# A change to a kernel

A Trainium2 kernel in raw Bass. Each change is traced through the code before it is run; then its result is given, and at the end why.

## The inputs

From the reference program:

~~~python
D_MODEL = 1024
BATCH = 1
SEQ = 256
DEPTH = 1
DEC_BATCH = 8
DEC_SEQ = 1
PAST_LEN = 1024
PAGE_SIZE = 128
R_HEADS = 4
R_DK = 128
R_DV = 256
R_CHUNK = 128
A_HEADS = 8
A_DH = 128
MOBA_BLOCK = 256
MOBA_TOPK = 3
Q_CHUNK = 64
ROPE_THETA = 10000.0
N_GROUPS = 4
EXPERTS_PER_GROUP = 8
N_EXPERTS = N_GROUPS * EXPERTS_PER_GROUP
D_EXPERT = 256
TOP_K_INNER = 2
EPS = 1e-6
R_QK_W = R_HEADS * R_DK
R_V_W = R_HEADS * R_DV
A_W = A_HEADS * A_DH
D_IN = 2 * R_QK_W + 2 * R_V_W + 3 * A_W + 2 * D_MODEL
kernel_name = 'retention_moba_hier_moe_step'
_drawn_inputs = setup_inputs
def setup_inputs(seed: int = 0) -> dict:
    key = jax.random.key(seed)
    ks = jax.random.split(key, 20)
    n_pages = PAST_LEN // PAGE_SIZE
    n_used = DEC_BATCH * n_pages
    n_pool = (n_used * 5 + 3) // 4
    perm = jax.random.permutation(ks[0], n_pool)
    page_table = perm[:n_used].reshape(DEC_BATCH, n_pages).astype(jnp.int32)
    f32 = jnp.float32
    nrm = lambda k, shape, s: jax.random.normal(k, shape, f32) * s
    return {
        'x_prompt': nrm(ks[1], (BATCH, SEQ, D_MODEL), 1.0),
        'x_sample': nrm(ks[2], (DEC_BATCH, DEC_SEQ, D_MODEL), 1.0),
        'cache_k': nrm(ks[3], (DEPTH, n_pool, PAGE_SIZE, A_HEADS, A_DH), 1.0),
        'cache_v': nrm(ks[4], (DEPTH, n_pool, PAGE_SIZE, A_HEADS, A_DH), 1.0),
        'state_ret': nrm(ks[5], (DEPTH, DEC_BATCH, R_HEADS, R_DK, R_DV), 0.1),
        'page_table': page_table,
        'norm_mix': 1.0 + nrm(ks[6], (DEPTH, D_MODEL), 0.02),
        'w_in': nrm(ks[7], (DEPTH, D_MODEL, D_IN), D_MODEL ** -0.5),
        'w_ret_o': nrm(ks[8], (DEPTH, R_V_W, D_MODEL), R_V_W ** -0.5),
        'w_att_o': nrm(ks[9], (DEPTH, A_W, D_MODEL), A_W ** -0.5),
        'w_o': nrm(ks[10], (DEPTH, D_MODEL, D_MODEL), D_MODEL ** -0.5),
        'norm_ffn': 1.0 + nrm(ks[11], (DEPTH, D_MODEL), 0.02),
        'w_router_group': nrm(ks[12], (DEPTH, D_MODEL, N_GROUPS), D_MODEL ** -0.5),
        'b_router_group': nrm(ks[13], (DEPTH, N_GROUPS), 0.01),
        'w_router_expert': nrm(ks[14], (DEPTH, D_MODEL, N_GROUPS, EXPERTS_PER_GROUP), D_MODEL ** -0.5),
        'b_router_expert': nrm(ks[15], (DEPTH, N_GROUPS, EXPERTS_PER_GROUP), 0.01),
        'w_gate': nrm(ks[16], (DEPTH, N_EXPERTS, D_MODEL, D_EXPERT), D_MODEL ** -0.5),
        'w_up': nrm(ks[17], (DEPTH, N_EXPERTS, D_MODEL, D_EXPERT), D_MODEL ** -0.5),
        'w_down': nrm(ks[18], (DEPTH, N_EXPERTS, D_EXPERT, D_MODEL), D_EXPERT ** -0.5),
        'norm_final': 1.0 + nrm(ks[19], (D_MODEL,), 0.02),
    }
def setup_inputs(seed=0):
    import zlib
    import numpy as np
    out = dict(_drawn_inputs(seed))
    spreads = {}
    factors = {'b_router_group': 8.0, 'b_router_expert': 5.99, 'norm_final': 2.826}
    for name, (base, spread) in spreads.items():
        noise = np.random.default_rng([zlib.crc32(name.encode()), seed]).standard_normal(out[name].shape)
        drawn = base * np.exp(spread * noise) if base else spread * noise
        out[name] = __import__('jax').numpy.asarray(drawn.astype(out[name].dtype))
    for name, factor in factors.items():
        out[name] = (out[name] * factor).astype(out[name].dtype)
    return out
~~~

## The kernel

This version passes the check below. Parts that the changes do not touch are left out, as marked.

~~~python
from contextlib import ExitStack
import numpy as np
import concourse.bass as bass
from concourse import mybir
from concourse.alu_op_type import AluOpType as ALU
ACT = mybir.ActivationFunctionType
AX = mybir.AxisListType
F32 = mybir.dt.float32
I32 = mybir.dt.int32
P = 128
DM = 1024
KT = DM // P
S = 256
NB = 8
T = S + NB
RH, RDV = 4, 256
AH, DH = 8, 128
PAST = 1024
NPG = PAST // P
NPOOL = 80
G, EPG = 4, 8
NE = G * EPG
DE = 256
FB = DE // P
CAP = 64
XT = (2 * T) // (CAP + 1)
NT = NE + XT
BIG = 1.0e30
EPS = 1e-6
TOPK = 3
ROWS = (P, P, NB)
_WIDTHS = [("ident", P), ("ones", P), ("upper", P), ("causal", 3 * P), ("rmask", RH * P), ("rdec", RH * P),
# ... lines 33 to 39 left out
CW = _at
def shape_constants():
    c = np.zeros((P, CW), np.float32)
    def put(name, value, rows=P):
        a, b = COL[name]
        c[:rows, a:b] = np.asarray(value, np.float32).reshape(-1, b - a)
# ... lines 46 to 54 left out
    put("rdec", np.tile(np.exp(ld[:, None] * (i + 1)).reshape(1, -1), (P, 1)))
# ... lines 56 to 64 left out
    put("edge", np.tile(CAP * np.arange(NT + 1), (P, 1)))
    put("slot", np.tile(np.arange(CAP), (P, 1)))
    put("first", np.tile(CAP * np.arange(NE), (P, 1)))
    put("gidx", np.tile(np.arange(G), (P, 1)))
    put("eidx", np.tile(np.arange(EPG), (P, 1)))
    put("tok", i[:, None] + P * np.arange(3)[None, :])
    put("tile", np.tile(np.arange(XT), (P, 1)))
    put("diag", np.tile(np.eye(NB).reshape(1, -1), (P, 1)))
    put("own", np.tile(np.eye(AH), (NB, 1)), NB * AH)
    n, m = np.meshgrid(np.arange(4), np.arange(4), indexing="ij")
    put("before", np.tile((m < n).reshape(1, -1), (P, 1)))
    put("after", np.tile((m > n).reshape(1, -1), (P, 1)))
    put("spread", np.repeat(np.eye(NB), AH, 1), NB)
    return c
LD = [float(np.log(1.0 - 2.0 ** (-5.0 - h))) for h in range(RH)]
ZR = 1024
RING = 6
UC = 256
N_IN = 8192 // UC
N_ATT, N_RET, N_GATE = 12, 12, 8
N_O = DM // UC
N_V = NB * NPG // 2
U_RETO = N_IN
U_V = U_RETO + N_O
U_ATTO = U_V + N_V
U_WO = U_ATTO + N_O
U_MOE = U_WO + N_O
KRING = 3
N_FIRST = 6
def in_column(n):
    if n < N_ATT:
        return 3072 + UC * n
    if n < N_ATT + N_RET:
        return UC * (n - N_ATT)
    return UC * n
def unit_signals(n):
    return 32 if U_V <= n < U_ATTO else 16
def slot_value(n):
    return sum(unit_signals(k) for k in range(n % RING, n + 1, RING))
def pages_until(n):
    return 0 if n < N_FIRST else (NB * NPG * (n - N_FIRST + 1)) // (N_IN - N_FIRST)
def build(nc, x_prompt, x_sample, cache_k, cache_v, state_ret, page_table, norm_mix, w_in, w_ret_o, w_att_o,
          w_o, norm_ffn, w_rg, b_rg, w_re, b_re, w_gate, w_up, w_down, norm_final, consts,
          y_prompt, y_sample, k_prompt, v_prompt, ret_prompt, k_sample, v_sample, ret_sample):
    ctx = ExitStack()
    with ctx:
        def sb(name, shape, dt=F32):
            return ctx.enter_context(nc.sbuf_tensor(name, shape, dt))
        def pb(name, shape):
            return ctx.enter_context(nc.psum_tensor(name, shape, F32))
        def sem(name):
            return ctx.enter_context(nc.semaphore(name))
        h2_rows = nc.dram_tensor("h2_rows", [T, DM], F32, kind="Internal").ap()
        y_rows = nc.dram_tensor("y_rows", [NT * CAP, DM], F32, kind="Internal").ap()
        ring = [sb(f"ring{i}", [P, 2048]) for i in range(RING)]
        kpage = [sb(f"kpage{i}", [P, DM]) for i in range(KRING)]
        cst = sb("cst", [P, CW])
        gain = sb("gain", [P, DM])
        xs = sb("xs", [P, 3, DM])
        hT = sb("hT", [P, KT, T])
        zatt = sb("zatt", [P, 2, 3072])
        zret = sb("zret", [P, 2, 3072])
        zdec = sb("zdec", [NB, 4096])
        attT = sb("attT", [P, AH, T])
        retT = sb("retT", [P, AH, T])
        zt = [sb(f"zt{i}", [P, T]) for i in range(2)]
        qb = [sb(f"qb{i}", [P, DM]) for i in range(2)]
        junkx = qb[1]
        scores = sb("scores", [P, NPG, NB * AH])
        vnT = sb("vnT", [P, NB * AH])
        sn8 = sb("sn8", [NB, AH])
# ... lines 136 to 140 left out
        st = sb("st", [P, 16])
# ... lines 142 to 149 left out
        wr = sb("wr", [P, KT, G + NE])
        brt = sb("brt", [P, G + NE])
        hnat = zret[:, :, :].rearrange("p a b -> p (a b)")[:, 0:3 * DM].rearrange("p (t d) -> p t d", t=3)
# ... lines 153 to 186 left out
        def small(rows, *dims):
            w = int(np.prod(dims))
            ap = rt[0:rows, r_at[0]:r_at[0] + w]
            r_at[0] += w
            if len(dims) == 2:
                ap = ap.rearrange("p (a b) -> p a b", a=dims[0])
            if len(dims) == 3:
                ap = ap.rearrange("p (a b c) -> p a b c", a=dims[0], b=dims[1])
            return ap
# ... lines 196 to 202 left out
        ge, rem, onA, onB = small(P, NT + 1), small(P, 1), small(P, 6, CAP), small(P, 6, NT)
        xcum, xt2, xexp, xall = small(1, NE), small(1, NE), small(1, XT + 1), small(1, 1)
        assert r_at[0] <= 3584
        zps = [pb(f"zps{i}", [P, 512]) for i in range(2)]
        nps = [pb(f"nps{i}", [P, 512]) for i in range(2)]
        bps = pb("bps", [P, 1024])
        mps = pb("mps", [P, 1024])
        def cc(name, rows=P):
            a, b = COL[name]
            return cst[0:rows, a:b]
        ident, ones, upper = cc("ident"), cc("ones"), cc("upper")
        (s_x, s_gain, s_const, s_tab, s_router_in) = map(sem, ("x_in", "gain_in", "const_in", "page_table_in", "router_in"))
        slot_in = [sem(f"slot_in{i}") for i in range(RING)]
        k_in = [sem(f"k_in{i}") for i in range(KRING)]
        v_used, e_G, page_done, dve, acts = map(sem, ("v_used", "e_G", "page_done", "dve_chain", "act_chain"))
        h_ready, hT_ps, hT_done = map(sem, ("h_ready", "hT_ps", "hT_done"))
        z_ready, zt_done, n_ready, n_done = map(sem, ("z_ready", "zt_done", "n_ready", "n_done"))
        z_free = [sem(f"z_free{i}") for i in range(2)]
        rope_done, pchain = map(sem, ("rope_done", "pool_chain"))
        qb_ps, qb_done = map(sem, ("qb_ps", "qb_done"))
        out_done = sem("out_done")
        a_T, a_Tc, a_S, a_P, a_PT, a_PTc, a_O, a_Oc, a_mx, a_ex, a_sc = map(sem, (
            "a_T", "a_Tc", "a_S", "a_P", "a_PT", "a_PTc", "a_O", "a_Oc", "a_mx", "a_ex", "a_sc"))
        r_T, r_Tc, r_B, r_Bc, r_Bs, r_qd, r_C, r_fin, r_N, r_X, r_Xc, r_sig, r_st = map(sem, (
            "r_T", "r_Tc", "r_B", "r_Bc", "r_Bs", "r_qd", "r_C", "r_fin", "r_N", "r_X", "r_Xc", "r_sig", "r_st"))
        d_T, d_Tc, d_V, d_S, d_O, d_mul, d_sig, d_N, d_X, d_Xc, d_qm = map(sem, (
            "d_T", "d_Tc", "d_V", "d_S", "d_O", "d_mul", "d_sig", "d_N", "d_X", "d_Xc", "d_qm"))
        st_in = [sem(f"st_in{i}") for i in range(2)]
        st_out = [sem(f"st_out{i}") for i in range(2)]
        kd_done = sem("kd_done")
        f_S, f_mx, f_ex, f_P, f_PT, f_PTc, f_att, f_new, f_nT, f_mm = map(sem, (
            "f_S", "f_mx", "f_ex", "f_P", "f_PT", "f_PTc", "f_att", "f_new", "f_nT", "f_mm"))
        m_done, h2_out, pw_zero, f_vo, f_own = map(sem, ("m_done", "h2_out", "pw_zero", "f_vo", "f_own"))
        h2_ready, h2T_ps, h2T_done, t_log, t_oh, t_pos, t_x, t_exp, t_tabs, t_idx, t_lhs, t_e2 = map(sem, (
            "h2_ready", "h2T_ps", "h2T_done", "t_log", "t_oh", "t_pos", "t_x", "t_exp", "t_tabs", "t_idx", "t_lhs", "t_e2"))
        x_in2 = [sem(f"xg_in{i}") for i in range(2)]
        e_T, e_Tc, e_GU, e_sg, e_ac, e_H, e_Hc, e_D, e_Dc = map(sem, (
            "e_T", "e_Tc", "e_GU", "e_sg", "e_ac", "e_H", "e_Hc", "e_D", "e_Dc"))
        y_out = [sem(f"y_out{i}") for i in range(2)]
        y_fill = sem("y_fill")
        o_w, pe_turn, pool_turn = map(sem, ("o_w", "pe_turn", "pool_turn"))
        o_x = sem("o_x")
        fg_in = [sem(f"fg_in{i}") for i in range(2)]
        fy = sem("fy")
        fgain = sem("fgain")
        block = ctx.enter_context(nc.Block())
        @block.sync
        def _(sp):
            sp.dma_start(ptab[:, :], page_table.rearrange("b n -> (b n)").rearrange("(o n) -> o n", o=1)).then_inc(s_tab, 16)
            def slot_free(n):
                old = n - RING
                if old < 0:
                    return
                if old < U_RETO:
                    sp.wait_ge(z_ready, 2 * (old + 1))
                elif old < U_V:
                    sp.wait_ge(z_ready, 2 * (old - U_RETO + 1) + 64)
                elif old < U_ATTO:
                    sp.wait_ge(v_used, old - U_V + 1)
                else:
                    sp.wait_ge(z_ready, 2 * (old - U_ATTO + 1) + 72)
            def unit(n, out, src):
                slot_free(n)
                sp.dma_start(out, src).then_inc(slot_in[n % RING], 16)
            def col_unit(n, w, c, inner):
                src = w.rearrange("(p k) c -> p k c", k=KT) if inner else w.rearrange("(k p) c -> p k c", p=P)
                unit(n, ring[n % RING][:, :].rearrange("p (k c) -> p k c", k=KT), src[:, :, c:c + UC])
            tab_waited = False
            pages = 0
            for n in range(N_IN):
                col_unit(n, w_in[0], in_column(n), True)
                if n >= 3 and not tab_waited:
                    sp.wait_ge(s_tab, 16)
                    tab_waited = True
                while pages < pages_until(n):
                    p = pages
                    if p >= KRING:
                        sp.wait_ge(page_done, p - KRING + 1)
                    pid = sp.value_load(ptab[0:1, p:p + 1], min_val=0, max_val=NPOOL - 1)
                    sp.dma_start(kpage[p % KRING][:, :],
# ... lines 283 to 297 left out
            def expert_unit(k, e):
                s = (U_MOE + k) % RING
                if k % 3 == 2:
                    sp.dma_start(ring[s][:, :].rearrange("p (f n) -> p f n", f=FB),
                                 w_down[0, bass.ds(e, 1)].rearrange("o (f p) n -> p (o f) n", p=P)).then_inc(slot_in[s], 16)
                else:
                    w = w_gate if k % 3 == 0 else w_up
                    sp.dma_start(ring[s][:, :],
                                 w[0, bass.ds(e, 1)].rearrange("o (p k) f -> p (o k f)", k=KT)).then_inc(slot_in[s], 16)
            for k in range(6):
                slot_free(U_MOE + k)
                expert_unit(k, k // 3)
            with sp.Fori(1, NE // 2) as i:
                for k in range(6):
                    sp.wait_ge((e_G, e_GU, e_D)[k % 3], i * 2 + (k // 3 - 1))
                    expert_unit(k, i * 2 + k // 3)
            sp.wait_ge(t_exp, 1)
            extra = sp.value_load(texp_i[0:1, XT:XT + 1], min_val=0, max_val=XT)
            with sp.Fori(0, XT // 2) as j:
                for a in range(2):
                    with sp.If(extra > j * 2 + a):
                        ex = sp.value_load(texp_i[0:1, bass.ds(j * 2 + a, 1)], min_val=0, max_val=NE - 1)
                        for k in range(3):
                            sp.wait_ge((e_G, e_GU, e_D)[k], j * 2 + (NE + a - 1))
                            expert_unit(3 * a + k, ex)
        @block.gpsimd
        def _(pool):
            link_n = [0]
            def link(ins):
                link_n[0] += 1
                ins.then_inc(pchain, 1)
                pool.wait_ge(pchain, link_n[0])
            def rope(z, zd, c, q, cd=0):
                for x, tmp, rows, t0, nt in ((z, rtmp, P, 0, 2), (zd, rtmd, NB, 2, 1)):
                    v = (x[:, 0:2, c:c + 256] if nt == 2 else x[0:NB, c + cd:c + cd + 256].unsqueeze(1))
                    a0, _ = COL["rope"]
                    tab = cst[0:rows, a0 + 256 * t0:a0 + 256 * (t0 + nt)].rearrange("p (t f d) -> p t f d", t=nt, f=4)
                    cos, sin = (tab[:, :, f + (2 if q else 0), :] for f in (0, 1))
                    for h in range(2):
                        x1, x2 = v[:, :, 128 * h:128 * h + 64], v[:, :, 128 * h + 64:128 * h + 128]
                        ta, tb = tmp[0:rows, 0:nt, h, 0:64], tmp[0:rows, 0:nt, h, 64:128]
                        pool.tensor_tensor(ta, x2, sin, ALU.mult)
                        link(pool.tensor_tensor(tb, x1, sin, ALU.mult))
                        pool.tensor_tensor(x1, x1, cos, ALU.mult)
                        link(pool.tensor_tensor(x2, x2, cos, ALU.mult))
                        pool.tensor_tensor(x1, x1, ta, ALU.subtract)
                        link(pool.tensor_tensor(x2, x2, tb, ALU.add))
            for k in range(XT * CAP // S):
                pool.dma_start(y_rows[NE * CAP + S * k:NE * CAP + S * (k + 1), :], x_prompt[0]).then_inc(y_fill, 16)
            pool.wait_ge(s_const, 16)
            for n in range(8):
                pool.wait_ge(n_done, 4 * (n + 1))
                rope(zatt, zdec, 256 * n, n < 4)
                pool.sem_inc(rope_done, 1)
            for t in range(2):
                pool.dma_start(k_prompt[0, 0].rearrange("s h d -> s (h d)")[P * t:P * (t + 1), :],
                               zatt[:, t, 1024:2048]).then_inc(out_done, 16)
            pool.dma_start(k_sample[0, :, 0].rearrange("b h d -> b (h d)"), zdec[0:NB, 1024:2048]).then_inc(out_done, 16)
            pool.wait_ge(n_done, 4 * N_ATT)
            for t in range(2):
                pool.dma_start(v_prompt[0, 0].rearrange("s h d -> s (h d)")[P * t:P * (t + 1), :],
                               zatt[:, t, 2048:3072]).then_inc(out_done, 16)
            pool.dma_start(v_sample[0, :, 0].rearrange("b h d -> b (h d)"), zdec[0:NB, 2048:3072]).then_inc(out_done, 16)
            for n in range(4):
                pool.wait_ge(n_done, 4 * (N_ATT + n + 1))
                rope(zret, zdec, 256 * n, n < 2, ZR)
                pool.sem_inc(rope_done, 1)
            a, b_ = COL["kdec"]
            for t in range(2):
                pool.tensor_tensor(kdd[:, t, :, :], zret[:, t, 512:1024].rearrange("p (h d) -> p h d", h=RH),
                                   cst[:, a:b_].unsqueeze(2).to_broadcast([P, RH, P]), ALU.mult).then_inc(kd_done, 1)
            pool.wait_ge(a_O, AH)
            for b in range(2):
                pool.dma_start(stt[b], state_ret[0, b].rearrange("h k v -> k h v")).then_inc(st_in[b], 16)
            for b in range(NB):
                pool.wait_ge(d_S, RH * (b + 1))
                pool.dma_start(ret_sample[0, b].rearrange("h k v -> k h v"), snw[b % 2]).then_inc(st_out[b % 2], 16)
                if b + 2 < NB:
                    pool.dma_start(stt[b % 2], state_ret[0, b + 2].rearrange("h k v -> k h v")).then_inc(st_in[b % 2], 16)
            pool.wait_ge(r_X, RH)
            pool.memset(pw, 0.0).then_inc(pw_zero, 1)
            for t, r in enumerate(ROWS):
                pool.wait_ge(h2_ready, t + 1)
                pool.dma_start(h2_rows[P * t:P * t + r, :], h2n[0:r, t, :]).then_inc(h2_out, 16)
            pool.wait_ge(h2_out, 48)
            pool.wait_ge(t_idx, 1)
            def gather(par):
                pool.indirect_dma_start(out=xg[par], out_offset=None, in_=h2_rows,
                                        in_offset=bass.IndirectOffsetOnAxis(ap=tcol[:, par:par + 1], axis=0),
                                        bounds_check=T - 1, oob_is_err=False).then_inc(x_in2[par], 16)
# ... lines 388 to 401 left out
            with pool.Fori(0, XT) as j:
                with pool.If(extra > j):
# ... lines 404 to 409 left out
                    pool.sem_inc(pool_turn, 1)
            pool.wait_ge(y_fill, 16 * (XT * CAP // S))
            pool.wait_ge(y_out[0], 16 * (NE // 2))
            pool.wait_ge(y_out[1], 16 * (NE // 2))
            for q in range(6):
                t, k = q // 2, q % 2
                r = ROWS[t]
                if q >= 2:
                    pool.wait_ge(fy, t)
                pool.indirect_dma_start(out=fbuf[k][0:r, :], out_offset=None, in_=y_rows,
                                        in_offset=bass.IndirectOffsetOnAxis(ap=taddr_i[0:r, 2 * t + k:2 * t + k + 1], axis=0),
                                        bounds_check=NT * CAP - 1, oob_is_err=False).then_inc(fg_in[k], 16)
            pool.wait_ge(out_done, 16 * 6)
            pool.wait_ge(st_out[0], 64)
            pool.wait_ge(st_out[1], 64)
        @block.scalar
        def _(act):
            act.dma_start(cst[:, :], consts).then_inc(s_const, 16)
            def load_x():
                for t in range(2):
                    act.dma_start(xs[:, t, :], x_prompt[0, P * t:P * (t + 1), :]).then_inc(s_x, 16)
                act.dma_start(xs[0:NB, 2, :], x_sample.rearrange("b s d -> (b s) d")).then_inc(s_x, 16)
            load_x()
            act.dma_start(gain[:, :], norm_mix.partition_broadcast(P).rearrange("p o d -> p (o d)")).then_inc(s_gain, 16)
            act.dma_start(wr[:, :, 0:G], w_rg[0].rearrange("(p k) g -> p k g", k=KT)).then_inc(s_router_in, 16)
            act.dma_start(wr[:, :, G:G + NE], w_re[0].rearrange("(p k) g e -> p k (g e)", k=KT)).then_inc(s_router_in, 16)
            act.dma_start(brt[:, 0:G], b_rg.partition_broadcast(P).rearrange("p o d -> p (o d)")).then_inc(s_router_in, 16)
            act.dma_start(brt[:, G:G + NE], b_re.partition_broadcast(P).rearrange("p o g e -> p (o g e)")).then_inc(s_router_in, 16)
            chain = [0]
            def link(ins):
                chain[0] += 1
                ins.then_inc(acts, 1)
                act.wait_ge(acts, chain[0])
            def copy(out, in_):
                return act.activation(out, in_, ACT.Copy)
            act.wait_ge(h_ready, 3)
            act.dma_start(gain[:, :], norm_ffn.partition_broadcast(P).rearrange("p o d -> p (o d)")).then_inc(s_gain, 16)
            for k in range(KT):
                act.wait_ge(hT_ps, k + 1)
                copy(hT[:, k, :], zps[k % 2][:, 0:T]).then_inc(hT_done, 1)
            def qbcast(b):
                act.wait_ge(qb_ps, b + 1)
                if b >= 2:
                    act.wait_ge(page_done, NPG * (b - 1))
                copy(qb[b % 2][:, :], bps[:, :]).then_inc(qb_done, 1)
            def rows_of(q):
                act.wait_ge(n_ready, q + 1)
                z, c = (zatt, P * q) if q < 24 else (zret, P * (q - 24))
                ps = nps[q % 2][:, 0:384].rearrange("p (t d) -> p t d", t=3)
                if q == 24:
                    act.wait_ge(f_nT, 1)
                    act.wait_ge(out_done, 96)
                copy(z[:, :, c:c + P], ps[:, 0:2, :]).then_inc(n_done, 1)
                c += 0 if q < 24 else ZR
                copy(zdec[0:NB, c:c + P], ps[0:NB, 2, :]).then_inc(n_done, 1)
            def block_rows(m):
                act.wait_ge(z_ready, m + 1)
                if m >= 2:
                    act.wait_ge(n_ready, m - 1)
                if 16 <= m < 24:
                    h = m - 16
                    copy(vnT[:, h:64:8], zps[m % 2][:, S:T]).then_inc(f_new, 1)
                copy(zt[m % 2][:, :], zps[m % 2][:, 0:T]).then_inc(zt_done, 1)
                if m >= 1:
                    rows_of(m - 1)
            for n in range(N_ATT + N_RET):
# ... lines 476 to 478 left out
                for fb in range(2):
                    block_rows(2 * n + fb)
                    if n >= N_ATT:
                        s = 2 * (n - N_ATT) + fb
                        if s % 3 == 0 and s > 0:
                            act.wait_ge(a_O, s // 3)
                            copy(attT[:, s // 3 - 1, 0:S], mps[:, 0:S]).then_inc(a_Oc, 1)
                        h, k = s // 3, s % 3
                        if k == 0:
                            act.wait_ge(a_T, h + 1)
                            copy(qkT[:, :], mps[:, 0:512]).then_inc(a_Tc, 1)
                        if k == 1:
                            act.wait_ge(a_mx, h + 1)
                            for t, (lo, hi) in enumerate(((0, 128), (128, 384))):
                                act.activation(sm[:, lo:hi], sm[:, lo:hi], ACT.Exp, bias=st[:, t:t + 1],
                                               accum_out=st[:, 2 + t:3 + t]).then_inc(a_ex, 1)
                        if k == 2:
                            act.wait_ge(a_PT, h + 1)
                            copy(pT[:, :], mps[:, 512:896]).then_inc(a_PTc, 1)
            rows_of(47)
            act.wait_ge(a_O, AH)
            copy(attT[:, AH - 1, 0:S], mps[:, 0:S]).then_inc(a_Oc, 1)
            act.wait_ge(n_done, 96)
            act.wait_ge(d_T, 1)
            copy(qkd[:, :, :].rearrange("p a b -> p (a b)"), mps[:, 0:64]).then_inc(d_Tc, 1)
            for n in range(N_GATE):
                for b in range(NB):
                    if pages_until(23 + n) <= NPG * b < pages_until(24 + n):
                        qbcast(b)
                for fb in range(2):
                    m = 48 + 2 * n + fb
                    act.wait_ge(z_ready, m + 1)
                    act.activation(sigT[:, 2 * n + fb, :], zps[m % 2][:, 0:T], ACT.Sigmoid).then_inc(z_free[m % 2], 1)
                    s = 2 * n + fb
                    r, k = s // 4, s % 4
                    if k == 0:
                        act.wait_ge(r_T, r + 1)
                        if r >= 1:
                            act.wait_ge(r_N, r)
                        copy(qkT[:, :], nps[0][:, :]).then_inc(r_Tc, 1)
                        act.activation(rsig[:, :, :], zret[:, :, 2048 + RDV * r:2048 + RDV * (r + 1)], ACT.Sigmoid).then_inc(r_sig, 1)
                    if k == 1:
                        act.wait_ge(r_B, r + 1)
                        act.wait_ge(r_Bc, r + 1)
                        copy(s1[:, :], nps[1][:, 256:512]).then_inc(r_Bs, 1)
                    if k == 3:
                        act.wait_ge(r_fin, r + 1)
                        act.dma_start(ret_prompt[0, 0, r], sfin[:, :]).then_inc(r_st, 16)
                        act.wait_ge(r_X, r + 1)
                        copy(retT[:, 2 * r:2 * r + 2, 0:S], nps[1][:, :].rearrange("p (a b) -> p a b", a=2)).then_inc(r_Xc, 1)
                b = n
                act.wait_ge(st_in[b % 2], 16 * (b // 2 + 1))
                for h in range(RH):
                    act.activation(stt[b % 2][:, h, :], stt[b % 2][:, h, :], ACT.Copy,
                                   scale=float(np.exp(LD[h]))).then_inc(d_mul, 1)
            act.wait_ge(qb_ps, NB)
            act.activation(rgd, zdec[0:NB, ZR + 2048:ZR + 3072], ACT.Sigmoid).then_inc(d_sig, 1)
            act.wait_ge(d_X, 1)
            copy(retT[:, :, S:T], nps[0][:, 0:64].rearrange("p (k b) -> p k b", k=8)).then_inc(d_Xc, 1)
            act.wait_ge(f_mx, 1)
            act.activation(sc64, sc64, ACT.Exp, bias=sm64[:, 2:3], accum_out=sm64[:, 3:4]).then_inc(f_ex, 1)
            act.activation(sm64[:, 4:5], sm64[:, 1:2], ACT.Exp, bias=sm64[:, 2:3]).then_inc(f_ex, 1)
            act.wait_ge(f_PT, 1)
            act.wait_ge(pw_zero, 1)
            for p in range(NPG):
                copy(pw_own[p], bps[:, 64 * p:64 * (p + 1)].rearrange("p (b h) -> p b h", b=NB)).then_inc(f_PTc, 1)
            act.wait_ge(y_fill, 16 * (XT * CAP // S))
            act.wait_ge(st_out[0], 16 * NB // 2)
            act.wait_ge(st_out[1], 16 * NB // 2)
# ... lines 548 to 550 left out
            for c in range(2):
                copy(sc64[:, 512 * c:512 * (c + 1)], nps[c][0:64, :]).then_inc(f_vo, 1)
            for k in range(8):
                m, q = 80 + k, 48 + k
                act.wait_ge(z_ready, m + 1)
                act.wait_ge(n_ready, q - 1)
                copy(zt[m % 2][:, :], zps[m % 2][:, 0:T]).then_inc(zt_done, 1)
            for k in range(KT):
                act.wait_ge(h2T_ps, k + 1)
                copy(h2T[:, k, :], zps[k % 2][:, 0:T]).then_inc(h2T_done, 1)
            act.wait_ge(t_lhs, 1)
            act.activation(tex1, tex1, ACT.Exp).then_inc(t_e2, 1)
            def x_copy(par, n):
                act.wait_ge(e_T, n)
                copy(xgT[par], zps[par][:, :]).then_inc(e_Tc, 1)
            def silu(par, n):
                act.wait_ge(e_GU, n)
                act.activation(hid[par], nps[par][0:CAP, 0:DE], ACT.Silu).then_inc(e_sg, 1)
            def h_copy(par, n, used):
                act.wait_ge(e_H, n)
                if used is not None:
                    act.wait_ge(e_D, used)
                copy(acT[par], zps[par][:, 0:FB * CAP]).then_inc(e_Hc, 1)
            def store(par, n, row):
                act.wait_ge(e_Dc, n)
                act.dma_start(y_rows[row, :], ysb[par]).then_inc(y_out[par], 16)
            x_copy(0, 1)
            silu(0, 1)
# ... lines 579 to 595 left out
            extra = act.value_load(texp_i[0:1, XT:XT + 1], min_val=0, max_val=XT)
            with act.Fori(0, XT) as j:
                with act.If(extra > j):
                    x_copy(0, j + (NE + 1))
                    silu(0, j + (NE + 1))
                    h_copy(0, j + (NE + 1), j + NE)
                    store(0, j + (NE + 1), bass.ds(j * CAP + NE * CAP, CAP))
            act.dma_start(gain[:, :], norm_final.rearrange("(o d) -> o d", o=1).partition_broadcast(P)
                          .rearrange("p o d -> p (o d)")).then_inc(fgain, 16)
            for t in range(3):
                act.wait_ge(o_x, t + 1)
                out = y_prompt[0, P * t:P * (t + 1), :] if t < 2 else y_sample.rearrange("b s d -> (b s) d")
                act.dma_start(out, xs[0:ROWS[t], t, :]).then_inc(o_w, 16)
            act.wait_ge(o_w, 48)
            act.wait_ge(r_st, 16 * RH)
        @block.tensor
        def _(pe):
            pe.wait_ge(s_const, 16)
            def tr(out, in_, rows):
                return pe.transpose(out, in_, ident[0:rows, 0:rows])
            def all_tiles(ps, src, k):
                for t, r in enumerate(ROWS):
                    mm = tr(ps[:, P * t:P * t + r], src[0:r, t, k:DM:KT], r)
                return mm
            pe.wait_ge(h_ready, 3)
            for k in range(KT):
                if k >= 2:
                    pe.wait_ge(hT_done, k - 1)
                all_tiles(zps[k % 2], hnat, k).then_inc(hT_ps, 1)
            pe.wait_ge(hT_done, KT)
            def features(n, fb, m, rhs):
                if fb == 0:
                    pe.wait_ge(slot_in[n % RING], slot_value(n))
                w = ring[n % RING][:, :].rearrange("p (k c) -> p k c", k=KT)
                for k in range(KT):
                    mm = pe.matmul(zps[m % 2][:, 0:T], w[:, k, P * fb:P * (fb + 1)], rhs[:, k, :],
                                   start=(k == 0), stop=(k == KT - 1))
                mm.then_inc(z_ready, 1)
            def rows_of(q, zi):
                pe.wait_ge(zt_done, q + 1)
                if q >= 2:
                    pe.wait_ge(n_done, 2 * (q - 1))
                for t, r in enumerate(ROWS):
                    mm = tr(nps[q % 2][0:r, P * t:P * (t + 1)], zt[zi][:, P * t:P * t + r], P)
                mm.then_inc(n_ready, 1)
            def qbcast(b):
                if b == 0:
                    pe.wait_ge(rope_done, 4)
                if b >= 1:
                    pe.wait_ge(qb_done, b)
                for c in range(2):
                    mm = pe.matmul(bps[:, 512 * c:512 * (c + 1)], ident[0:NB, b:b + 1].to_broadcast([NB, P]),
                                   qrow[:, 512 * c:512 * (c + 1)], start=True, stop=True)
                mm.then_inc(qb_ps, 1)
# ... lines 650 to 703 left out
            def d_out(b):
                if b == 0:
                    pe.wait_ge(d_Tc, 1)
                    pe.wait_ge(d_qm, 1)
                pe.wait_ge(d_S, RH * (b + 1))
                for h in range(RH):
                    mm = pe.matmul(mps[0:NB, RDV * h:RDV * (h + 1)], qmask[:, h, b, :], snw[b % 2][:, h, :],
                                   start=(b == 0 and h % 2 == 0), stop=(b == NB - 1),
                                   skip_group_check=True)
                mm.then_inc(d_O, 1)
# ... lines 714 to 781 left out
            pe.wait_ge(z_free[0], 8)
            pe.matmul(zps[0][0:64, 0:AH], cc("spread", NB), sn8[:, :], start=True, stop=True).then_inc(f_S, 1)
            pe.wait_ge(d_N, 1)
            pe.wait_ge(r_N, RH)
# ... lines 786 to 832 left out
                        pe.wait_ge(zt_done, 48 + k - 1)
                    features(U_WO + n, fb, m, mT)
                    if k >= 1:
                        rows_of(48 + k - 1, (m - 1) % 2)
            rows_of(55, 1)
            pe.wait_ge(h2_ready, 3)
            pe.wait_ge(zt_done, 56)
            for k in range(KT):
                if k >= 2:
                    pe.wait_ge(h2T_done, k - 1)
                all_tiles(zps[k % 2], h2n, k).then_inc(h2T_ps, 1)
            pe.wait_ge(h2T_done, KT)
            pe.wait_ge(s_router_in, 64)
            for t, r in enumerate(ROWS):
                for k in range(KT):
                    mm = pe.matmul(bps[0:r, 64 * t:64 * t + G + NE], h2T[:, k, P * t:P * t + r], wr[:, k, :],
                                   start=(k == 0), stop=(k == KT - 1))
            mm.then_inc(t_log, 1)
            pe.wait_ge(t_oh, 1)
            for t, r in enumerate(ROWS):
                for u in range(t + 1):
                    ru = ROWS[u]
                    lhs = ones[0:ru, 0:r] if u < t else upper[0:ru, 0:r]
                    pe.matmul(mps[0:r, NE * t:NE * (t + 1)], lhs, oh[0:ru, u, :], start=(u == 0), stop=(u == t))
            for t, r in enumerate(ROWS):
# ... lines 858 to 871 left out
            def x_tr(par, x_value, h_used):
                if h_used is not None:
                    pe.wait_ge(e_Hc, h_used)
                pe.wait_ge(x_in2[par], x_value)
                pe.sem_inc(pe_turn, 1)
                for k in range(KT):
                    mm = pe.transpose(zps[par][:, CAP * k:CAP * (k + 1)], xg[par][:, k:DM:KT], ident[0:CAP, 0:CAP])
                mm.then_inc(e_T, 1)
            def gate_up(par, half, n, more):
                pe.wait_ge(e_Tc, n)
                for a in range(2):
                    s = 3 * half + a
                    pe.wait_ge(slot_in[sl[s]], more + landed[s])
                    w = ring[sl[s]][:, :].rearrange("p (k f) -> p k f", k=KT)
                    for k in range(KT):
                        mm = pe.matmul(nps[par][0:CAP, DE * a:DE * (a + 1)], xgT[par][:, CAP * k:CAP * (k + 1)], w[:, k, :],
                                       start=(k == 0), stop=(k == KT - 1))
                    mm.then_inc((e_G, e_GU)[a], 1)
            def h_tr(par, n):
                pe.wait_ge(e_ac, n)
                pe.sem_inc(pe_turn, 1)
                for f in range(FB):
                    mm = pe.transpose(zps[par][:, CAP * f:CAP * (f + 1)], hid[par][:, P * f:P * (f + 1)], ident[0:CAP, 0:CAP])
                mm.then_inc(e_H, 1)
# ... lines 896 to 937 left out
        def _(v):
            chain = [0]
            def link(ins):
                chain[0] += 1
                ins.then_inc(dve, 1)
                v.wait_ge(dve, chain[0])
            def rsqrt(y, x, t):
                link(v.tensor_scalar(t.bitcast(I32), x.bitcast(I32), 1, None, ALU.logical_shift_right))
                link(v.tensor_scalar(y.bitcast(I32), t.bitcast(I32), -1.0, float(0x5F3759DF), ALU.mult, ALU.add))
                for _ in range(4):
                    link(v.scalar_tensor_tensor(out=t, in0=y, scalar=x, in1=y, op0=ALU.mult, op1=ALU.mult))
                    link(v.tensor_scalar(t, t, -0.5, 1.5, ALU.mult, ALU.add))
                    link(v.tensor_tensor(y, y, t, ALU.mult))
            def norm_rows(src, gain, out, t, ready):
                r = ROWS[t]
                link(v.tensor_tensor_reduce(junkx[0:r, :], src[0:r, t, :], src[0:r, t, :], 1.0, 0.0, ALU.mult, ALU.add,
                                            st[0:r, 8:9]))
                link(v.tensor_scalar(st[0:r, 9:10], st[0:r, 8:9], 1.0 / DM, EPS, ALU.mult, ALU.add))
                rsqrt(st[0:r, 10:11], st[0:r, 9:10], st[0:r, 11:12])
                link(v.scalar_tensor_tensor(out=out[0:r, t, :], in0=src[0:r, t, :], scalar=st[0:r, 10:11],
                                            in1=gain[0:r, :], op0=ALU.mult, op1=ALU.mult))
                if ready is not None:
                    v.sem_inc(ready, 1)
            v.wait_ge(s_x, 48)
            v.wait_ge(s_gain, 16)
            v.wait_ge(s_const, 16)
            for t in range(3):
                norm_rows(xs, gain, hnat, t, h_ready)
            pages = 0
            def page(p):
                b, pg = p // NPG, p % NPG
                v.wait_ge(k_in[p % KRING], 16 * (p // KRING + 1))
                if pg == 0:
                    v.wait_ge(qb_done, b + 1)
                for h in range(AH):
                    kh = kpage[p % KRING][:, P * h:P * (h + 1)]
                    ins = v.tensor_tensor_reduce(kh, kh, qb[b % 2][:, P * h:P * (h + 1)], 1.0, 0.0, ALU.mult, ALU.add,
                                                 scores[:, pg, AH * b + h:AH * b + h + 1])
                ins.then_inc(page_done, 1)
            def a_soft(h):
# ... lines 978 to 1005 left out
            def r_soft(r, k):
                if k == 1:
                    v.wait_ge(r_Tc, r + 1)
                    a, _ = COL["rdec"]
                    if r >= 1:
                        v.wait_ge(r_C, r)
                    v.tensor_tensor(qdT[:, :], qkT[:, 128:256], cst[:, a + P * r:a + P * (r + 1)], ALU.mult).then_inc(r_qd, 1)
                    v.wait_ge(r_B, r + 1)
                    a, _ = COL["rmask"]
# ... lines 1015 to 1031 left out
            def group_norm(o, sig, gate, rows):
                link(v.bn_stats(gst[0:rows, 0:6], o))
                link(v.bn_aggr(gst[0:rows, 6:8], gst[0:rows, 0:6]))
                link(v.tensor_scalar(gst[0:rows, 9:10], gst[0:rows, 7:8], EPS, None, ALU.add))
                rsqrt(gst[0:rows, 8:9], gst[0:rows, 9:10], gst[0:rows, 10:11])
                v.tensor_scalar(gy[0:rows, :], o, gst[0:rows, 6:7], gst[0:rows, 8:9], ALU.subtract, ALU.mult)
                link(v.tensor_tensor(gate, gate, sig, ALU.mult))
                link(v.tensor_tensor(gate, gate, gy[0:rows, :], ALU.mult))
# ... lines 1040 to 1081 left out
            v.tensor_tensor(w1, w1, cc("before", 64), ALU.mult)
            link(v.tensor_tensor(w2, w2, cc("after", 64), ALU.mult))
# ... lines 1084 to 1100 left out
            for k in range(8):
                m = 64 + k
                v.wait_ge(z_ready, m + 1)
                v.tensor_tensor(mT[:, k, :], zps[m % 2][:, 0:T], sigT[:, k, :], ALU.mult).then_inc(z_free[m % 2], 1)
            v.wait_ge(f_PT, 1)
            v.wait_ge(f_new, 8)
# ... lines 1107 to 1111 left out
            for k in range(8):
                m = 72 + k
                v.wait_ge(z_ready, m + 1)
                v.tensor_tensor(mtmp[k % 2], zps[m % 2][:, 0:T], sigT[:, 8 + k, :], ALU.mult).then_inc(z_free[m % 2], 1)
                v.wait_ge(z_free[m % 2], (m - 48) // 2 + 1)
                v.tensor_tensor(mT[:, k, :], mT[:, k, :], mtmp[k % 2], ALU.add).then_inc(m_done, 1)
            v.wait_ge(s_x, 96)
            for k in range(8):
                q = 48 + k
                v.wait_ge(n_ready, q + 1)
                ps = nps[q % 2][:, 0:384].rearrange("p (t d) -> p t d", t=3)
                v.tensor_tensor(xs[:, 0:2, P * k:P * (k + 1)], xs[:, 0:2, P * k:P * (k + 1)], ps[:, 0:2, :],
                                ALU.add).then_inc(n_done, 1)
                v.tensor_tensor(xs[0:NB, 2, P * k:P * (k + 1)], xs[0:NB, 2, P * k:P * (k + 1)], ps[0:NB, 2, :],
                                ALU.add).then_inc(n_done, 1)
            v.wait_ge(n_done, 112)
            v.wait_ge(s_gain, 32)
            for t in range(3):
                norm_rows(xs, gain, h2n, t, h2_ready)
            link(v.memset(lg, 0.0))
            v.wait_ge(t_log, 1)
            for t, r in enumerate(ROWS):
                ins = v.tensor_tensor(lg[0:r, t, :], bps[0:r, 64 * t:64 * t + G + NE], brt[0:r, :], ALU.add)
                link(ins)
            gl = lg[:, :, 0:G]
            def first_max(vals, w, idx, mx, hot, tmp):
                wide = [P, 3, w]
                ix = idx.unsqueeze(1).to_broadcast(wide)
                link(v.tensor_reduce(mx, vals, AX.X, ALU.max))
                link(v.tensor_tensor(tmp, vals, mx.unsqueeze(2).to_broadcast(wide), ALU.is_lt))
                link(v.tensor_scalar(tmp, tmp, 64.0, None, ALU.mult))
                link(v.tensor_tensor(tmp, tmp, ix, ALU.add))
                link(v.tensor_reduce(imin, tmp, AX.X, ALU.min))
                link(v.tensor_tensor(hot, imin.unsqueeze(2).to_broadcast(wide), ix, ALU.is_equal))
# ... lines 1146 to 1213 left out
            def hidden(par, n):
                v.wait_ge(e_sg, n)
                v.tensor_tensor(hid[par], hid[par], nps[par][0:CAP, DE:2 * DE], ALU.mult).then_inc(e_ac, 1)
            def y_copy(par, n, out_value):
                v.wait_ge(e_D, n)
                if out_value is not None:
                    v.wait_ge(y_out[par], out_value)
                v.tensor_copy(ysb[par], (bps, mps)[par][0:CAP, :]).then_inc(e_Dc, 1)
# ... lines 1222 to 1248 left out
_IN = ["x_prompt", "x_sample", "cache_k", "cache_v", "state_ret", "page_table", "norm_mix", "w_in", "w_ret_o", "w_att_o",
       "w_o", "norm_ffn", "w_router_group", "b_router_group", "w_router_expert", "b_router_expert", "w_gate", "w_up",
       "w_down", "norm_final"]
_OUT = [(1, S, DM), (NB, 1, DM), (1, 1, S, AH, DH), (1, 1, S, AH, DH), (1, 1, RH, P, RDV), (1, NB, 1, AH, DH),
        (1, NB, 1, AH, DH), (1, NB, RH, P, RDV)]
def kernel(**inputs):
# ... lines 1255 to 1258 left out
    for name in _IN:
        a = np.ascontiguousarray(inputs[name])
        arrays["in_" + name] = a
        args.append(nc.dram_tensor("in_" + name, a.shape, mybir.dt.from_np(a.dtype), kind="ExternalInput").ap())
    arrays["shape_constants"] = shape_constants()
    args.append(nc.dram_tensor("shape_constants", [P, CW], F32, kind="ExternalInput").ap())
    for i, shape in enumerate(_OUT):
        args.append(nc.dram_tensor(f"out_{i}", list(shape), F32, kind="ExternalOutput").ap())
# ... lines 1267 to 1270 left out
~~~

## The check

Each version is built for the chip and then run in the instruction-level simulator with its race detector on. The run must end, and the outputs must be finite and agree with the reference within bounds. A version can fail by a data race, a semaphore race, a deadlock, NaN or inf, wrong values, a read of memory that it has not written, or a refusal by the build. The simulator fills memory that was never written with NaN and refuses most reads of bytes that still belong to an earlier tile.

## Change 1, to the kernel above

~~~diff
--- before.py
+++ after.py
@@ -120,6 +120,7 @@
         kpage = [sb(f"kpage{i}", [P, DM]) for i in range(KRING)]
         cst = sb("cst", [P, CW])
         gain = sb("gain", [P, DM])
+        gT = sb("gT", [P, KT])
         xs = sb("xs", [P, 3, DM])
         hT = sb("hT", [P, KT, T])
         zatt = sb("zatt", [P, 2, 3072])
@@ -212,6 +213,7 @@
             return cst[0:rows, a:b]
         ident, ones, upper = cc("ident"), cc("ones"), cc("upper")
         (s_x, s_gain, s_const, s_tab, s_router_in) = map(sem, ("x_in", "gain_in", "const_in", "page_table_in", "router_in"))
+        s_ident, s_gT, h_sq, h_rs = map(sem, ("ident_in", "gain_column_in", "h_square", "h_rsqrt"))
         slot_in = [sem(f"slot_in{i}") for i in range(RING)]
         k_in = [sem(f"k_in{i}") for i in range(KRING)]
         v_used, e_G, page_done, dve, acts = map(sem, ("v_used", "e_G", "page_done", "dve_chain", "act_chain"))
@@ -248,6 +250,9 @@
         block = ctx.enter_context(nc.Block())
         @block.sync
         def _(sp):
+            for t in range(2):
+                sp.dma_start(xs[:, t, :], x_prompt[0, P * t:P * (t + 1), :]).then_inc(s_x, 16)
+            sp.dma_start(xs[0:NB, 2, :], x_sample.rearrange("b s d -> (b s) d")).then_inc(s_x, 16)
             sp.dma_start(ptab[:, :], page_table.rearrange("b n -> (b n)").rearrange("(o n) -> o n", o=1)).then_inc(s_tab, 16)
             def slot_free(n):
                 old = n - RING
@@ -342,8 +347,7 @@
                         link(pool.tensor_tensor(x2, x2, cos, ALU.mult))
                         pool.tensor_tensor(x1, x1, ta, ALU.subtract)
                         link(pool.tensor_tensor(x2, x2, tb, ALU.add))
-            for k in range(XT * CAP // S):
-                pool.dma_start(y_rows[NE * CAP + S * k:NE * CAP + S * (k + 1), :], x_prompt[0]).then_inc(y_fill, 16)
+            pool.dma_start(wr[:, :, G:G + NE], w_re[0].rearrange("(p k) g e -> p k (g e)", k=KT)).then_inc(s_router_in, 16)
             pool.wait_ge(s_const, 16)
             for n in range(8):
                 pool.wait_ge(n_done, 4 * (n + 1))
@@ -366,6 +370,8 @@
             for t in range(2):
                 pool.tensor_tensor(kdd[:, t, :, :], zret[:, t, 512:1024].rearrange("p (h d) -> p h d", h=RH),
                                    cst[:, a:b_].unsqueeze(2).to_broadcast([P, RH, P]), ALU.mult).then_inc(kd_done, 1)
+            for k in range(XT * CAP // S):
+                pool.dma_start(y_rows[NE * CAP + S * k:NE * CAP + S * (k + 1), :], x_prompt[0]).then_inc(y_fill, 16)
             pool.wait_ge(a_O, AH)
             for b in range(2):
                 pool.dma_start(stt[b], state_ret[0, b].rearrange("h k v -> k h v")).then_inc(st_in[b], 16)
@@ -424,17 +430,13 @@
             pool.wait_ge(st_out[1], 64)
         @block.scalar
         def _(act):
-            act.dma_start(cst[:, :], consts).then_inc(s_const, 16)
+            act.dma_start(gT[:, :], norm_mix.rearrange("o (p k) -> p (o k)", k=KT)).then_inc(s_gT, 16)
+            act.dma_start(cst[:, 0:2 * P], consts[:, 0:2 * P]).then_inc(s_ident, 16)
+            act.dma_start(cst[:, 2 * P:CW], consts[:, 2 * P:CW]).then_inc(s_const, 16)
             def load_x():
                 for t in range(2):
                     act.dma_start(xs[:, t, :], x_prompt[0, P * t:P * (t + 1), :]).then_inc(s_x, 16)
                 act.dma_start(xs[0:NB, 2, :], x_sample.rearrange("b s d -> (b s) d")).then_inc(s_x, 16)
-            load_x()
-            act.dma_start(gain[:, :], norm_mix.partition_broadcast(P).rearrange("p o d -> p (o d)")).then_inc(s_gain, 16)
-            act.dma_start(wr[:, :, 0:G], w_rg[0].rearrange("(p k) g -> p k g", k=KT)).then_inc(s_router_in, 16)
-            act.dma_start(wr[:, :, G:G + NE], w_re[0].rearrange("(p k) g e -> p k (g e)", k=KT)).then_inc(s_router_in, 16)
-            act.dma_start(brt[:, 0:G], b_rg.partition_broadcast(P).rearrange("p o d -> p (o d)")).then_inc(s_router_in, 16)
-            act.dma_start(brt[:, G:G + NE], b_re.partition_broadcast(P).rearrange("p o g e -> p (o g e)")).then_inc(s_router_in, 16)
             chain = [0]
             def link(ins):
                 chain[0] += 1
@@ -442,11 +444,18 @@
                 act.wait_ge(acts, chain[0])
             def copy(out, in_):
                 return act.activation(out, in_, ACT.Copy)
-            act.wait_ge(h_ready, 3)
-            act.dma_start(gain[:, :], norm_ffn.partition_broadcast(P).rearrange("p o d -> p (o d)")).then_inc(s_gain, 16)
+            act.wait_ge(s_x, 48)
+            act.activation(qb[0][:, :], xs[:, 1, :], ACT.Square, accum_out=st[:, 13:14]).then_inc(h_sq, 1)
+            act.wait_ge(h_rs, 1)
+            act.activation(hnat[:, 1, :], xs[:, 1, :], ACT.Copy, scale=st[:, 10:11]).then_inc(h_ready, 1)
+            act.wait_ge(s_gT, 16)
             for k in range(KT):
                 act.wait_ge(hT_ps, k + 1)
-                copy(hT[:, k, :], zps[k % 2][:, 0:T]).then_inc(hT_done, 1)
+                act.activation(hT[:, k, :], zps[k % 2][:, 0:T], ACT.Copy, scale=gT[:, k:k + 1]).then_inc(hT_done, 1)
+            act.dma_start(gain[:, :], norm_ffn.partition_broadcast(P).rearrange("p o d -> p (o d)")).then_inc(s_gain, 16)
+            act.dma_start(wr[:, :, 0:G], w_rg[0].rearrange("(p k) g -> p k g", k=KT)).then_inc(s_router_in, 16)
+            act.dma_start(brt[:, 0:G], b_rg.partition_broadcast(P).rearrange("p o d -> p (o d)")).then_inc(s_router_in, 16)
+            act.dma_start(brt[:, G:G + NE], b_re.partition_broadcast(P).rearrange("p o g e -> p (o g e)")).then_inc(s_router_in, 16)
             def qbcast(b):
                 act.wait_ge(qb_ps, b + 1)
                 if b >= 2:
@@ -610,7 +619,7 @@
             act.wait_ge(r_st, 16 * RH)
         @block.tensor
         def _(pe):
-            pe.wait_ge(s_const, 16)
+            pe.wait_ge(s_ident, 16)
             def tr(out, in_, rows):
                 return pe.transpose(out, in_, ident[0:rows, 0:rows])
             def all_tiles(ps, src, k):
@@ -623,6 +632,7 @@
                     pe.wait_ge(hT_done, k - 1)
                 all_tiles(zps[k % 2], hnat, k).then_inc(hT_ps, 1)
             pe.wait_ge(hT_done, KT)
+            pe.wait_ge(s_const, 16)
             def features(n, fb, m, rhs):
                 if fb == 0:
                     pe.wait_ge(slot_in[n % RING], slot_value(n))
@@ -958,11 +968,25 @@
                                             in1=gain[0:r, :], op0=ALU.mult, op1=ALU.mult))
                 if ready is not None:
                     v.sem_inc(ready, 1)
+            link(v.memset(st[:, 14:15], 1.0))
             v.wait_ge(s_x, 48)
-            v.wait_ge(s_gain, 16)
+            v.tensor_tensor_reduce(junkx[:, :], xs[:, 0, :], xs[:, 0, :], 1.0, 0.0, ALU.mult, ALU.add, st[:, 12:13])
+            link(v.tensor_tensor_reduce(junkx[0:NB, :], xs[0:NB, 2, :], xs[0:NB, 2, :], 1.0, 0.0, ALU.mult, ALU.add,
+                                        st[0:NB, 14:15]))
+            v.wait_ge(h_sq, 1)
+            hx, hy, ht = st[:, 12:15], st[:, 9:12], st[:, 6:9]
+            link(v.tensor_scalar(hx, hx, 1.0 / DM, EPS, ALU.mult, ALU.add))
+            link(v.tensor_scalar(ht.bitcast(I32), hx.bitcast(I32), 1, None, ALU.logical_shift_right))
+            link(v.tensor_scalar(hy.bitcast(I32), ht.bitcast(I32), -1.0, float(0x5F3759DF), ALU.mult, ALU.add))
+            for _ in range(3):
+                link(v.tensor_tensor(ht, hy, hy, ALU.mult))
+                link(v.tensor_tensor(ht, ht, hx, ALU.mult))
+                link(v.tensor_scalar(ht, ht, -0.5, 1.5, ALU.mult, ALU.add))
+                link(v.tensor_tensor(hy, hy, ht, ALU.mult))
+            v.sem_inc(h_rs, 1)
+            v.tensor_scalar(hnat[:, 0, :], xs[:, 0, :], st[:, 9:10], None, ALU.mult).then_inc(h_ready, 1)
+            v.tensor_scalar(hnat[0:NB, 2, :], xs[0:NB, 2, :], st[0:NB, 11:12], None, ALU.mult).then_inc(h_ready, 1)
             v.wait_ge(s_const, 16)
-            for t in range(3):
-                norm_rows(xs, gain, hnat, t, h_ready)
             pages = 0
             def page(p):
                 b, pg = p // NPG, p % NPG
@@ -1125,7 +1149,7 @@
                 v.tensor_tensor(xs[0:NB, 2, P * k:P * (k + 1)], xs[0:NB, 2, P * k:P * (k + 1)], ps[0:NB, 2, :],
                                 ALU.add).then_inc(n_done, 1)
             v.wait_ge(n_done, 112)
-            v.wait_ge(s_gain, 32)
+            v.wait_ge(s_gain, 16)
             for t in range(3):
                 norm_rows(xs, gain, h2n, t, h2_ready)
             link(v.memset(lg, 0.0))
~~~

### Trace

1. The hunks in order.
 - New SBUF tile `gT` [128, 8], 32 bytes per partition.
 - Four semaphores: `s_ident`, `s_gT`, `h_sq`, `h_rs`.
 - sync: three x loads into `xs` on `s_x`, ahead of the page table.
 - gpsimd: the `y_fill` loop leaves the top; the `w_re` load into `wr[:, :, G:G+NE]` takes its place on `s_router_in`.
 - gpsimd: the `y_fill` loop returns after the `kdd` products.
 - scalar: `gT` load, `cst` split at column 256, and `load_x()`, the norm_mix gain and the router loads removed from the head.
 - scalar: Square of tile 1 into `qb[0]` with its sum in `st[:, 13:14]`; tile 1 scaled into `hnat`; hT copies scaled by `gT`; the norm_ffn gain and three router loads after them.
 - tensor: first wait becomes `s_ident`; `s_const` is waited after the hT loop.
 - vector: one joint rsqrt over `st` columns 12:15, replacing three `norm_rows` calls.
 - vector: the later `s_gain` wait drops from 32 to 16.

2. x loads. sync issues three DMAs, +16 each, so `s_x` reaches 48 only when all have landed. Scalar and vector both wait for 48. The `def load_x()` stays, and `v.wait_ge(s_x, 96)` needs 48 more. The second call would sit in lines 548 to 550, which are left out; the diff does not touch them. Any such reload follows scalar's waits on `hT_ps`, and PE reaches those only after `h_ready` is 3, when every early read of `xs` has ended. Waits of 48 and 96 are full totals, so no partial count can pass them.

3. Constants. The first load covers columns 0 to 255, and `_WIDTHS` begins with ident (128) and ones (128). PE transposes read `ident` only, after `s_ident`. `upper`, `spread` and the rest come with `s_const`. After the hT loop PE waits for that too, before any later use. gpsimd reads rope and kdec columns after `s_const`. Vector reads `rdec`, `rmask` and others after its own `s_const` wait. Does vector use ident or ones without waiting for `s_ident`? No printed vector line does, and its later work follows PE through `qb_done`. That question has no line to support it.

4. Semaphore totals. `s_router_in`: one 16 from gpsimd, three from scalar, total 64, against `pe.wait_ge(s_router_in, 64)`. The two `wr` loads write columns 0:4 and 4:36 of each k, disjoint. `s_gain`: one load remains, 16, against the lowered wait of 16; `gain` has no earlier reader now, so its load needs no predecessor. `h_ready`: vector twice, scalar once, and PE waits for 3, the whole total. `y_fill`: XT = 528 // 65 = 8, so 8*64/256 = 2 DMAs and 32 on both its waits, as before.

5. Moved `y_fill`. Could the later position make a cycle? The loop sits before `pool.wait_ge(a_O, AH)`. It needs gpsimd to have finished rope, which depends on `n_done`. Scalar waits for `y_fill` only after the decode attention's copies, and those already wait for `pw_zero`, which gpsimd raises later in its own order than the loop. The new place is upstream of something scalar already required, so no new cycle forms. `y_rows` rows from 2048 on are written here; the overwriting stores by scalar follow its `y_fill` wait.

6. Startup cycle. Scalar: wait `s_x`, Square, `h_sq`, wait `h_rs`. Vector: memset, wait `s_x`, two reductions, wait `h_sq`, rsqrt, `h_rs`, two products. PE waits `h_ready` 3. Each arrow goes forward. The old `act.wait_ge(h_ready, 3)` guarded the reuse of `gain`; that buffer has no first use any more, so nothing is lost.

7. Initialised statistics. Vector reads `hx = st[:, 12:15]` on 128 rows. Column 12 is written on all rows by the first reduction. Column 13 is written on all rows by Square's `accum_out`. Column 14 is 1.0 everywhere from the linked memset, then rows 0 to 7 take the sum. The first reduction carries no increment; does the link on the second one cover it? ScalarE and VectorE queues are strict FIFO by the Trainium skill's PSUM page, and the passing rope relies on the same form on gpsimd (`ta` unlinked, `tb` linked). Column 13 waits on `h_sq`. No row is unwritten.

8. Overlapping junk. The first reduction writes `junkx[:, :]`, the second `junkx[0:NB, :]`, with no link between them. This is a same-engine write after write in FIFO order, and nobody reads those bytes. The skill's VectorE page measures stale same-engine reads after writes; it says nothing of reversed writes, and says the next op does not start until the pipe empties, except that an unheld op starts earlier. Whether the detector reports an overlapping write pair of one engine is not shown by the printed lines. This remains a modest risk.

9. Junk reuse. `qb[0]` is written by Square, then by `qbcast(0)` on the same engine, after `h_rs`, which vector raises only after `h_sq`; Square has completed. `qb[1]` is vector's junk, finished before `h_rs`, which scalar waits for before any qbcast. Ordered by semaphores in both cases.

10. Arithmetic. Columns: `hy = st[:, 9:12]`, so tile 0 uses column 9, tile 1 column 10, tile 2 column 11, as the three products read. `ht` is 6:9, disjoint from `hy`. Every dependent step is linked. Three Newton steps in place of four: the seed's error is near 3.4%, then about 2e-3, 5e-6 and below fp32 rounding. Rows 8 to 127 of column 14 hold 1.0 and stay finite.

11. Gain on hT. The transpose takes `src[0:r, t, k:DM:KT]`, so partition p of slice k is feature 8p + k. `gT` is `"o (p k) -> p (o k)"`, so `gT[p, k]` is feature 8p + k. It matches w_in's `"(p k) c -> p k c"`. The loads land before use through `s_gT`. A [128,1] scale pointer is an operand ACTIVATE takes, by the skill's ScalarE page; the input may be PSUM.

12. Aliasing. `hnat` is part of `zret`: the three writers touch separate 1024-column ranges, and rows 8 and up of tile 2 are not transposed. Scalar's later `zret` writes at q = 24 come long after PE's reads, by `hT_ps`. The scale read of `st[:, 10:11]` completes before `h_ready`, so later vector writes to `st`, in a_soft or `norm_rows`, follow through PE. a_soft is partly left out, but its inputs come from PE after that. Space grows by 32 bytes per partition, and the total cannot be formed.

13. Weighing. No fault is certain. The remaining doubts are the unlinked `junkx` overlap and, lesser, mixed DMA queues on `s_router_in`, whose only wait is the full total. The riskiest new access is the three-column read of `hx`, closed by `v.wait_ge(h_sq, 1)` and the link on the second reduction. The forecast is a pass, with a data race as the likeliest alternative.

Verdict before the run: it passes the check (chance of passing: 75 in 100).

### Result

The version failed with a data race.

~~~text
RaceCondition: Single-core race (core 0)
WRITE(qb1) without proper synchronization with prior op WRITE(qb1) which is DVE instruction #2, but this WRITE is only synchronized with DVE instructions through #1.
Prior Instruction I-5641 : DVE TENSOR_TENSOR_REDUCE wait:S[x_in]>=48 out=[dt.float32@qb1_set:[[1024, 128], [1, 1024]], dt.float32@st_set+12:[[16, 128], [1, 1]]] in=[dt.float32@xs_set:[[3072, 128], [1, 1024]], dt.float32@xs_set:[[3072, 128], [1, 1024]], 0, 1] isa_opcode=174 verify=True op_name=TENSOR_TENSOR_REDUCE rd1_en=True subdim=0 shape=CustomDveShape.TTSS imm2=0.0 row=1 perf_max=0 stateful=False 
Current Instruction I-5642 : DVE TENSOR_TENSOR_REDUCE out=[dt.float32@qb1_set:[[1024, 8], [1, 1024]], dt.float32@st_set+14:[[16, 8], [1, 1]]] in=[dt.float32@xs_set+2048:[[3072, 8], [1, 1024]], dt.float32@xs_set+2048:[[3072, 8], [1, 1024]], 0, 1] isa_opcode=174 verify=True op_name=TENSOR_TENSOR_REDUCE rd1_en=True subdim=0 shape=CustomDveShape.TTSS imm2=0.0 row=1 perf_max=0 stateful=False 
~~~

## Trying a fix

Step 8 names this overlap. I-5642 writes `junkx[0:NB, :]`, bytes of `qb1` that I-5641 (DVE #2) writes, while only #1, the `memset`, is waited for. Linking the first reduction orders both that overlap and `st` column 12's unlinked read through `hx`, which step 7 accepted.

~~~diff
--- before.py
+++ after.py
@@ -971,5 +971,5 @@
             link(v.memset(st[:, 14:15], 1.0))
             v.wait_ge(s_x, 48)
-            v.tensor_tensor_reduce(junkx[:, :], xs[:, 0, :], xs[:, 0, :], 1.0, 0.0, ALU.mult, ALU.add, st[:, 12:13])
+            link(v.tensor_tensor_reduce(junkx[:, :], xs[:, 0, :], xs[:, 0, :], 1.0, 0.0, ALU.mult, ALU.add, st[:, 12:13]))
             link(v.tensor_tensor_reduce(junkx[0:NB, :], xs[0:NB, 2, :], xs[0:NB, 2, :], 1.0, 0.0, ALU.mult, ALU.add,
                                         st[0:NB, 14:15]))
~~~

The first reduction now raises `dve`, and vector waits for it before the second, so the `qb1` writes and column 12 are ordered. `chain` counts the extra increment itself; no space total or cross-engine count changes. Scalar's Square does not wait on vector, so no cycle arises. The remaining risk is a fault hidden behind this early stop, such as the mixed-queue increments of `s_router_in` or a left-out reader of `st`; a pass is likely. Chance of passing: 85 in 100.

The patched version stopped with an error in the simulator.

~~~text
RuntimeError: Attempt to update semaphore #104 router_in but it's being used by a software dma
~~~

### A second try, on top of the first

The first fault is gone: the reported `qb1` race no longer appears, and a second fault that it hid now shows. The message names semaphore #104, `router_in`, as used by a software DMA when something else updates it. The change moves the `w_re` load to gpsimd, whose DMAs are software-generated, while scalar still issues three hardware-generated loads on the same `s_router_in`. Step 4 checked only the total, 16 plus 3 times 16, and step 13 passed the mixed queues as a lesser doubt. A repair that keeps both kinds of DMA must give them separate semaphores and still have PE wait for all four loads. A semaphore of its own for `w_re` keeps the load on gpsimd. PE then waits for 48 on one and 16 on the other. No other printed semaphore takes DMA increments from gpsimd and another engine.

~~~diff
--- before.py
+++ after.py
@@ -215,4 +215,5 @@
         (s_x, s_gain, s_const, s_tab, s_router_in) = map(sem, ("x_in", "gain_in", "const_in", "page_table_in", "router_in"))
         s_ident, s_gT, h_sq, h_rs = map(sem, ("ident_in", "gain_column_in", "h_square", "h_rsqrt"))
+        s_expert_in = sem("router_expert_in")
         slot_in = [sem(f"slot_in{i}") for i in range(RING)]
         k_in = [sem(f"k_in{i}") for i in range(KRING)]
@@ -348,5 +349,5 @@
                         pool.tensor_tensor(x1, x1, ta, ALU.subtract)
                         link(pool.tensor_tensor(x2, x2, tb, ALU.add))
-            pool.dma_start(wr[:, :, G:G + NE], w_re[0].rearrange("(p k) g e -> p k (g e)", k=KT)).then_inc(s_router_in, 16)
+            pool.dma_start(wr[:, :, G:G + NE], w_re[0].rearrange("(p k) g e -> p k (g e)", k=KT)).then_inc(s_expert_in, 16)
             pool.wait_ge(s_const, 16)
             for n in range(8):
@@ -853,5 +854,6 @@
                 all_tiles(zps[k % 2], h2n, k).then_inc(h2T_ps, 1)
             pe.wait_ge(h2T_done, KT)
-            pe.wait_ge(s_router_in, 64)
+            pe.wait_ge(s_router_in, 48)
+            pe.wait_ge(s_expert_in, 16)
             for t, r in enumerate(ROWS):
                 for k in range(KT):
~~~

Scalar's three loads now supply exactly 48 on `s_router_in`, and gpsimd's load exactly 16 on `s_expert_in`, so no kinds mix and PE's first read of `wr` follows all four. Vector's read of `brt` still follows PE through `t_log`. One more semaphore is taken, and the printed list leaves room. What remains is `s_x`, raised by sync and probably by scalar, both hardware-generated and apart in time, and anything later that this early stop still hides. Chance of passing: 83 in 100.

The patched version passed the check.

The pass confirms both mends: the link alone cleared the race, and separate semaphores with waits of 48 and 16 cleared the stop. The patch cures both but gives up unwaited issue of the second reduction; it was not run on a chip. Try 1 was wrong on column 12: the second reduction's `link` already covered it, as in the passing `v.tensor_scalar(gy[0:rows, :], ...)` before a linked product. Scalar's part in `s_x` rests on left-out lines.

## Why change 1 failed

The race message decides the first case: a DVE write over bytes that an earlier DVE write still owns needs a wait, and queue order does not serve. In the parent kernel, `norm_rows` wrapped each such reduction in `link`.

The message of the first try's run gives the other rule: the simulator refuses an update, here between gpsimd's software DMA and scalar's hardware-generated loads, of a semaphore that a software DMA is using. In the parent kernel scalar issued all four router loads, so the kinds never met.

A chip would likely not be harmed by the overlapping pair. Nothing reads the junk elements, the sums go to separate columns 12 and 14 of `st`, and `qb[1]` is rewritten before its real use. What a chip would do with the mixed increments on `s_router_in` is not shown.

The trace in hindsight. Step 8 reached the exact pair, "no link between them", and then ranked it "a modest risk" because the printed lines do not show whether the detector reports it. The replaced calls gave the clue: `norm_rows` links its `junkx` reduction, so the next tile's write to the same scratch was always waited for.

Step 7 cited `rope` as the same unlinked form. That bears on the sums in `st`, which step 7 asked about, and its answer for column 12 holds; `ta` and `tb` are disjoint slices, so the pattern says nothing of overlapping outputs.

Step 4 added up `s_router_in` correctly, and step 13 named its mixed queues as a lesser doubt, closed by the full total. The first try's run shows that the total is not enough: who generates each DMA counts too. The other printed gpsimd DMAs use semaphores that no other engine's DMA raises, such as `st_in` and `out_done`, and the patched version does the same for `w_re`.

To carry over. When linked instructions on the Vector engine are rewritten, compare the outputs of every unlinked neighbour, scratch outputs included. If they overlap, this checker demands a wait between them even when nobody reads the bytes. When a DMA moves to gpsimd, give it a semaphore that no other engine's DMA raises, and split the wait to match.
